# A change to a kernel

A Trainium2 kernel in raw Bass. Each change is traced through the code before it is run; then its result is given, and at the end why.

## The inputs

From the reference program:

~~~python
D_MODEL = 1024
BATCH = 1
SEQ = 256
DEPTH = 2
D_CONV = D_MODEL // 2
D_POOL = D_MODEL // 2
CONV_K = 31
POOL_WINDOWS = (2, 4, 8, 16)
N_POOL_GROUPS = len(POOL_WINDOWS)
POOL_GROUP = D_POOL // N_POOL_GROUPS
POOL_OUT_GROUP = D_MODEL // N_POOL_GROUPS
N_BRANCHES = 2
D_IN = 2 * D_CONV + D_POOL + N_BRANCHES * D_MODEL
N_EXPERT_GROUPS = 4
EXPERTS_PER_GROUP = 8
N_EXPERTS = N_EXPERT_GROUPS * EXPERTS_PER_GROUP
TOP_K = 2
D_EXPERT = D_MODEL // 4
N_MOD = 6
EPS = 1e-6
HEAD_DIM = 64
N_HEADS = D_MODEL // HEAD_DIM
SWA_Q_HEADS = N_HEADS // 2
SWA_KV_HEADS = max(1, SWA_Q_HEADS // 4)
MOBA_HEADS = N_HEADS - SWA_Q_HEADS
SWA_WIDTH = SWA_Q_HEADS * HEAD_DIM
SWA_KV_WIDTH = SWA_KV_HEADS * HEAD_DIM
MOBA_WIDTH = MOBA_HEADS * HEAD_DIM
MIX_WIDTH = SWA_WIDTH + MOBA_WIDTH
IN_COLS = SWA_WIDTH + 2 * SWA_KV_WIDTH + 3 * MOBA_WIDTH
SWA_WINDOW = 128
SWA_BLOCK = 128
MOBA_BLOCK = 256
MOBA_TOPK = 3
MOBA_Q_CHUNK = 128
T5_BUCKETS = 32
T5_MAX_DIST = 128
N_MOD_2 = 9
def setup_inputs(seed=0):
    out = dict(first_inputs(seed))
    for name, value in second_inputs(seed + 1).items():
        if name != "x":
            out[name + "_2"] = value
    return out
def setup_inputs(seed=0):
    import zlib
    import numpy as np
    out = dict(_drawn_inputs(seed))
    spreads = {}
    factors = {'conv_b': 4.547,
     'conv_ln_g': 3.743,
     'conv_ln_b': 7.085,
     'b_conv_out': 5.677,
     'b_router_group': 27.118,
     'b_router_expert': 6.597,
     'mix_b_in_2': 5.396,
     'attn_sinks_2': 4.4,
     'group_gain_2': 7.184,
     'ada_b_2': 2.836}
    for name, (base, spread) in spreads.items():
        noise = np.random.default_rng([zlib.crc32(name.encode()), seed]).standard_normal(out[name].shape)
        drawn = base * np.exp(spread * noise) if base else spread * noise
        out[name] = __import__('jax').numpy.asarray(drawn.astype(out[name].dtype))
    for name, factor in factors.items():
        out[name] = (out[name] * factor).astype(out[name].dtype)
    return out
~~~

## The kernel

This version passes the check below. Parts that the changes do not touch are left out, as marked.

~~~python
import math
from contextlib import ExitStack
import numpy as np
import concourse.bass as bass
from concourse import mybir
F32 = mybir.dt.float32
ALU = mybir.AluOpType
ACT = mybir.ActivationFunctionType
X = mybir.AxisListType.X
P = 128
T = 256
D = 1024
KD = D // P
TH = T // P
# ... lines 15 to 17 left out
KC = DC // P
TAPS = 31
PAD = TAPS - 1
WINDOWS = (2, 4, 8, 16)
UPAD = 16
GRP = 4
EPG = 8
NE = GRP * EPG
NL = GRP + NE
HD = 64
# ... lines 28 to 33 left out
UNITS_FF = 2816 // 256
RING = 4
# ... lines 36 to 41 stand in the diff
UNITS_1 = 48
ADA_2 = [0, 1, 2, 3] + [6 + 2 * i for i in range(8)]
# ... lines 44 to 51 left out
ROWS_2 = dict(ada=(0, 72), pre=(72, 24), post=(96, 24))
NR_2 = 120
ROWS_3 = dict(q=(0, 4), k=(4, 1), qb=(5, 4), kb=(9, 4), gain=(13, 8))
# ... lines 55 to 62 stand in the diff
def build(nc, a, out, scratch):
    with ExitStack() as ctx:
        def sb(name, shape):
            return ctx.enter_context(nc.sbuf_tensor(name, shape, F32))
        def sem(name):
# ... lines 68 to 83 stand in the diff
        invc = sb("invc", [P, KC, UPAD])
        stg = sb("stg", [P, 2, P])
        vec = sb("vec", [P, 2, P])
        mod = sb("mod", [P, 72])
        gs = sb("gs", [P, KD])
        cvec = sb("cvec", [P, 2 * KD])
        fvec = sb("fvec", [P, KD])
        wr = sb("wr", [P, KD, NL])
# ... lines 92 to 99 stand in the diff
            n = int(np.prod(shape))
            v = arena[:, at:at + n]
            if len(shape) == 2:
                v = v.rearrange("p (a b) -> p a b", a=shape[0])
            return v, at + n
        ga, at = carve(0, KD, T)
        gb, at = carve(at, KD, T)
        vpad, at = carve(at, KC, PAD + T)
        cv, at = carve(at, KC, T)
        sg, at = carve(at, KC, T)
# ... lines 110 to 118 stand in the diff
        qb, at = carve(at, 4, T)
        kb, at = carve(at, 4, T)
        vb, at = carve(at, TH, 2 * T)
        yT, at = carve(at, KD, T)
# ... lines 123 to 129 stand in the diff
        first_in, consts, init_t, init_v, bias_w, bias_r, bias_m, out_s, out_e, fin = (
            sem(n) for n in "first_in consts init_t init_v bias_w bias_r bias_m out_s out_e fin".split())
        arrived, all_in, layer_go = sem("arrived"), sem("all_in"), sem("layer_go")
        cleared = [sem(n) for n in NAMES] + [sem(n) for n in ("act_own", "dve_own", "pool_own", "pe_own")]
        S = Named(**{n: s for n, s in zip(NAMES, cleared)})
        act_own, dve_own, pool_own, pe_own = cleared[-4:]
        block = ctx.enter_context(nc.Block())
        class Own:
# ... lines 138 to 142 left out
            def wait(self):
                self.eng.wait_ge(self.s, self.n)
            def link(self, ins):
                self(ins)
                self.wait()
        def turn(blk, l, unit):
            return l * ((UNITS_1, UNITS_2)[blk] // RING) + (0, L * UNITS_1 // RING)[blk] + unit // RING
        def wait_landed(eng, blk, l, unit, extra=0):
            eng.wait_ge(landed[unit % RING], (turn(blk, l, unit) + extra + 1) * 48)
        def boundary(eng, own, n, clears=False):
            eng.drain().then_inc(arrived, 1)
            if clears:
                eng.wait_ge(arrived, (n + 1) * 4)
                eng.sem_inc(all_in, 1)
                first, last = cleared[0].num, cleared[-1].num
# ... lines 158 to 168 left out
        def row(v, blk_rows, name, i=0, n=1):
# ... lines 170 to 173 left out
        def _(sp):
# ... lines 175 to 204 left out
            def ffn_unit(l, f, unit, e, extra=0):
                acquire(1, l, unit, extra)
                for g, w in enumerate((a.ffn_w_gate_2, a.ffn_w_up_2)):
                    send(unit, w3(unit)[:, g], w[bass.ds(l, 1), f, :, bass.ds(e * 256, 256)].rearrange(
# ... lines 209 to 215 stand in the diff
            sp.dma_start(xin, a.x[0].rearrange("(h p) d -> p h d", p=P)).then_inc(first_in, 16)
            sp.dma_start(rt[0:BUCKETS, 0:NH], a.rel_bias_2).then_inc(first_in, 16)
            sp.dma_start(rt[0:BUCKETS, 16:16 + 384], a.bucket_onehot).then_inc(first_in, 16)
            sp.dma_start(gb.rearrange("p k t -> p (k t)")[0:NH, 0:384], a.mask).then_inc(first_in, 16)
            with sp.Fori(0, L) as l:
# ... lines 221 to 225 left out
                def rows(name, src):
                    at, n = ROWS_1[name]
# ... lines 228 to 261 left out
            with sp.Fori(0, L) as l:
# ... lines 263 to 296 left out
                with sp.Fori(0, 2) as i:
                    for j in range(4):
                        ffn_unit(l, 1, FFN_2B + j, i * 4 + j, i)
# ... lines 300 to 306 stand in the diff
        def _(pe):
            own = Own(pe, pe_own)
            mm = nc.tensor.matmul
            def project(dst, wk, rhs, n=KD):
                for k in range(n):
                    last = mm(dst, wk(k), rhs(k), start=(k == 0), stop=(k == n - 1))
                return last
            def hk(k):
# ... lines 315 to 323 left out
            def ada_sum(n, slot, bank):
                pe.wait_ge(S.ada_acc, n + 1)
                for c in range(AC):
                    last = mm(ps[:, bank, c:c + 1], acc[:, slot, c * P:(c + 1) * P], ones[:, 0:1],
                              start=True, stop=True)
                last.then_inc(S.ada_sum, 1)
# ... lines 330 to 355 stand in the diff
            pe.wait_ge(consts, 4)
            pe.transpose(ps[:, 4, 0:24], stg[0:24, 0, :], ident[0:24, 0:24]).then_inc(init_t, 1)
            for k in range(KD):
# ... lines 359 to 365 stand in the diff
               ).then_inc(init_t, 1)
            pe.wait_ge(bias_r, 32)
# ... lines 368 to 376 left out
            with pe.Fori(0, L) as l:
# ... lines 378 to 436 left out
                for j in range(4):
                    pe.wait_ge(S.yb, 2 * j + 2)
                    for c in range(2):
                        at = (2 * j + c) * P
# ... lines 441 to 446 left out
                for j in range(4):
# ... lines 448 to 454 left out
                    if j % 2:
                        pe.wait_ge(S.o_t, j + 1)
                        pe.sem_inc(free[unit % RING], 1)
# ... lines 458 to 461 left out
                    pe.wait_ge(S.h, KD + k + 1)
                for hf in range(TH):
# ... lines 464 to 493 stand in the diff
            with pe.Fori(0, L) as l:
                sum_squares(0)
# ... lines 496 to 501 left out
                for f in range(2):
                    base = UNITS_FF * f
                    units = FFN_2A if f == 0 else [FFN_2B + e for e in range(UNITS_FF)]
                    step = 2 if f == 0 else 1
                    if f:
# ... lines 507 to 526 stand in the diff
                    sum_squares(2)
                    for k in range(KD):
# ... lines 529 to 539 left out
                    for b in range(2):
                        for c in range(2):
                            at = (2 * b + c) * HD
# ... lines 543 to 621 left out
            for hf in range(TH):
                for k in range(KD):
                    at = hf * D + k * P
# ... lines 625 to 628 left out
        def _(eng):
            own = Own(eng, act_own)
            act_ = nc.scalar.activation
            def squares(n, src, ready, first, each=1):
                for k in range(KD):
                    if ready is not None:
                        eng.wait_ge(ready, first + k * each)
                    act_(tA[:, k, :], src(k), ACT.Square).then_inc(S.sq, 1)
            def root(n, width=D, bank=2, cols=T):
                eng.wait_ge(S.sum, n + 1)
                act_(std[:, 0:cols], ps[:, bank, 0:cols], ACT.Sqrt, bias=eps[:, 0:1], scale=1.0 / width
                     ).then_inc(S.std, 1)
            def shift(p, at, mods):
                eng.wait_ge(S.ada_mod, mods)
                for k in range(KD):
                    eng.wait_ge(S.hn, KD * p + k + 1)
# ... lines 645 to 653 stand in the diff
            act_(fvec[:], ps[:, 4, 16:24], ACT.Identity).then_inc(init_v, 1)
            eng.wait_ge(bias_w, 1)
# ... lines 656 to 660 left out
            with eng.Fori(0, L) as l:
# ... lines 662 to 679 left out
                for c in range(KC):
                    eng.wait_ge(S.lnc, c + 1)
                    act_(sg[:, c, :], cv[:, c, :], ACT.Square).then_inc(S.lnq, 1)
                eng.wait_ge(S.ln2, 1)
                act_(std[:, 0:T], ps[:, 7, 0:T], ACT.Sqrt, bias=eps[:, 0:1], scale=1.0 / DC).then_inc(S.lnd, 1)
                for c in range(KC):
                    eng.wait_ge(S.lnz, c + 1)
                    act_(cv[:, c, :], cv[:, c, :], ACT.Silu, bias=row(vA, ROWS_1, "ln_b", c),
                         scale=row(vA, ROWS_1, "ln_g", c)).then_inc(S.lns, 1)
# ... lines 689 to 708 stand in the diff
            boundary(eng, own, L + 1)
            with eng.Fori(0, L) as l:
# ... lines 711 to 713 left out
                for f in range(2):
                    if f:
# ... lines 716 to 724 stand in the diff
                    root(n)
                    if f:
                        continue
                    squares(2, xk, S.xp, 1)
# ... lines 729 to 739 left out
                    for i in range(NH + 3):
# ... lines 741 to 751 left out
                        if 0 <= t < NH:
# ... lines 753 to 755 left out
                            act_(pt[:, t % 2, :], ps[:, 6 + t % 2, 0:384], ACT.Identity).then_inc(S.pt, 1)
                        t = i - 3
                        if t >= 0 and t % 2:
                            eng.wait_ge(S.pv, t + 1)
                            act_(yT[:, t // 2, :], ps[:, t // 2 % 2, 0:T], ACT.Identity).then_inc(S.y, 1)
                    squares(3, lambda k: yT[:, k, :], S.y, 1)
                    root(3, DC, 2, 2 * T)
                    squares(4, lambda k: ps[:, 4 + k // 2, k % 2 * T:k % 2 * T + T], S.mm, 9 + 8, 0)
                    root(4)
# ... lines 765 to 771 stand in the diff
            v_ = nc.vector
            own = Own(eng, dve_own)
            def ada_unit(blk, l, unit, n, slot, cond, extra=0):
                wait_landed(eng, blk, l, unit, extra)
# ... lines 776 to 787 left out
            def ada_mod(n, bias_at, bank):
                eng.wait_ge(S.ada_sum, n + 1)
                v_.tensor_tensor(mod[:, bass.ds(n * AC, AC)], ps[:, bank, 0:AC], vA[:, bass.ds(n * AC + bias_at, AC)],
                                 ALU.add).then_inc(S.ada_mod, 1)
            def invert(n, cols=T):
                eng.wait_ge(S.std, n + 1)
                v_.reciprocal(rstd[:, 0:cols], std[:, 0:cols]).then_inc(S.rstd, 1)
            def normalize(n, p, scale_at, gain):
                own.link(v_.scalar_tensor_tensor(gs[:], mod[:, scale_at:scale_at + KD], 1.0, gain, ALU.add, ALU.mult))
                eng.wait_ge(S.rstd, n + 1)
# ... lines 798 to 806 stand in the diff
                own(v_.tensor_copy(vB[:, 0:n_b], ps[:, 4, 128:128 + n_b]))
                own.wait()
            v_.memset(ones[:], 1.0).then_inc(consts, 1)
# ... lines 810 to 826 left out
            with eng.Fori(0, L) as l:
# ... lines 828 to 907 left out
                wa, wb = rt[:, 106:108], rt[:, 108:110]
                og = rt[:, 112:120].rearrange("p (h n) -> p h n", h=TH)
                o1, o2, tin, cand = (rt[:, 120 + 16 * i:136 + 16 * i].rearrange("p (h n) -> p h n", h=TH)
                                     for i in range(4))
# ... lines 912 to 918 stand in the diff
                    own.link(v_.tensor_tensor(tmp, values, wide(top, n), ALU.is_equal))
                    for hf in range(TH):
                        own(v_.scalar_tensor_tensor(tmp[:, hf, :], tmp[:, hf, :], -64.0, iota[:, 0:n],
                                                    ALU.mult, ALU.add))
                    own.wait()
# ... lines 924 to 940 left out
                own.wait()
                own.link(v_.tensor_reduce(tin, sel.rearrange("p h g e -> p h e g"), X, ALU.add))
                own.link(v_.tensor_reduce(m1, tin, X, ALU.max))
                first_of(o1, tin, m1, c1, cand, EPG)
                own.link(v_.scalar_tensor_tensor(tin, o1, -3e38, tin, ALU.mult, ALU.add))
# ... lines 946 to 980 stand in the diff
                                            mod[:, 40 + k:41 + k], x[:, k, :], ALU.mult, ALU.add)
                boundary(eng, own, l + 1, clears=True)
            invert(0)
            eng.wait_ge(S.rstd, 1)
# ... lines 985 to 987 left out
            with eng.Fori(0, L) as l:
                def mod2(n):
                    ada_mod(n, 0, 3)
                def post(n, j, factor, gate_at, ready=None):
# ... lines 992 to 994 left out
                    eng.wait_ge(S.rstd, n + 1)
                    for k in range(KD):
                        v_.scalar_tensor_tensor(h[:, k, :], ps[:, 4 + k // 2, k % 2 * T:k % 2 * T + T],
                                                gs[:, k:k + 1], rstd[:, 0:T], ALU.mult, ALU.mult
                                                ).then_inc(S.post, 1)
# ... lines 1000 to 1006 stand in the diff
                    mod2(u)
                eng.wait_ge(S.ada_mod, 3)
                normalize(0, 0, 8, vA[:, 72:80])
                for f in range(2):
                    base = UNITS_FF * f
# ... lines 1012 to 1031 stand in the diff
                    if f:
                        continue
                    invert(2)
                    normalize(2, 1, 32, vA[:, 80:88])
                    eng.wait_ge(S.qk, 3)
# ... lines 1037 to 1044 left out
                    for i in range(NH + 1):
                        if i < NH:
                            st = stat[:, i % 4, :]
                            bank = ps[:, 4 + i % 2, :]
# ... lines 1049 to 1081 left out
        def _(eng):
            g_ = nc.gpsimd
# ... lines 1084 to 1087 left out
            own.wait()
            g_.affine_select(out=ident[:], in_=ident[:], compare_op=ALU.not_equal, fill=1.0, base=0,
                             pattern=[[-1, P]], channel_multiplier=1).then_inc(consts, 1)
            g_.affine_select(out=tmp, in_=tmp, compare_op=ALU.not_equal, fill=1.0, base=-(P - 1),
                             pattern=[[1, P]], channel_multiplier=1).then_inc(consts, 1)
            for g, w in enumerate(WINDOWS):
# ... lines 1094 to 1101 stand in the diff
                eng.wait_ge(S.upad, 1)
                own(g_.memset(w1[:, :, 0:UPAD], 0.0))
                own(g_.memset(w2[:, :, 0:UPAD], 0.0))
                eng.wait_ge(S.ev, 4)
                src = upad
                for s in range(KC):
                    dst = (w1, w2)[s % 2]
                    own.wait()
                    own(g_.tensor_tensor(dst[:, s:, 1 << s:], src[:, s:, 1 << s:], src[:, s:, 0:UPAD + T - (1 << s)],
                                         ALU.add))
                    src = dst
# ... lines 1113 to 1117 left out
                own.wait()
                g_.tensor_tensor(w1[:, :, UPAD:], w1[:, :, UPAD:], upad[:, :, UPAD:], ALU.subtract
                                 ).then_inc(S.pooled, 1)
                for j in range(4):
# ... lines 1122 to 1127 stand in the diff
                for n in range(3):
                    for k in range(KD):
                        eng.wait_ge(S.post, KD * n + k + 1)
                        g_.tensor_tensor(x[:, k, :], x[:, k, :], h[:, k, :], ALU.add).then_inc(S.xp, 1)
# ... lines 1132 to 1164 left out
~~~

## The check

Each version is built for the chip and then run in the instruction-level simulator with its race detector on. The run must end, and the outputs must be finite and agree with the reference within bounds. A version can fail by a data race, a semaphore race, a deadlock, NaN or inf, wrong values, a read of memory that it has not written, or a refusal by the build. The simulator fills memory that was never written with NaN and refuses most reads of bytes that still belong to an earlier tile.

## Change 1, to the kernel above

~~~diff
--- before.py
+++ after.py
@@ -36,6 +36,10 @@
 BUF = 3 * KD * 256
 COLS = 768
 AC = COLS // P
+ARENA = 10560
+SLOTS = 2 * T
+NARROW = 64
+HGW = SLOTS + T
 ADA_1 = [0, 1, 2, 4, 6, 8, 10, 12]
 WIN_1 = [3, 5, 7, 9, 11]
 BRANCH_1, OUT_1, EXPERT_1 = 13, [14, 15], 16
@@ -55,8 +59,8 @@
 NR_3 = 21
 SMALL_1, SMALL_2 = 13, 14
 NAMES = ("vec_t vec ada_acc ada_sum ada_mod sq sum std rstd hn h proj ev v conv ln1 lnc lnq ln2 lnd lnr lnz lns "
-         "upad pooled yb_t yb ya_t ya mix o_t xm log_t log ada_part lexp comb_t comb row_t row "
-         "gu sil prod cb act down xe mm qk vv S sc nm e p T pt pv y yn post xp end").split()
+         "upad pooled yb_t yb ya_t ya mix o_t xm log_t log ada_part lexp pad ht_t ht sel rank route gath_t gath "
+         "wt_t wt yt_t yt gu sil act down yev scat xe mm qk vv S sc nm e p T pt pv y yn post xp end").split()
 class Named(dict):
     def __getattr__(self, name):
         return self[name]
@@ -68,16 +72,15 @@
             return ctx.enter_context(nc.semaphore(name))
         ring = sb("ring", [P, RING, BUF])
         x = sb("x", [P, KD, T])
-        h = sb("h", [P, KD, T])
-        tA = sb("tA", [P, KD, T])
-        arena = sb("arena", [P, 10560])
-        silu = sb("silu", [P, 2, T])
-        prod = sb("prod", [P, 2, 2, T])
+        arena = sb("arena", [P, ARENA + 2 * KD * T])
+        h = arena[:, ARENA:ARENA + KD * T].rearrange("p (k t) -> p k t", k=KD)
+        tA = arena[:, ARENA + KD * T:].rearrange("p (k t) -> p k t", k=KD)
+        silu = sb("silu", [P, 2, 2, T])
         act = sb("act", [P, 2, 2, T])
         bias = sb("bias", [P, NH, T])
         acc = sb("acc", [P, 2, COLS])
         std = sb("std", [P, 2 * T])
-        rstd = sb("rstd", [P, 2 * T])
+        rstd = std
         ident = sb("ident", [P, P])
         ones = sb("ones", [P, P])
         eps = sb("eps", [P, 1])
@@ -92,8 +95,10 @@
         rb = sb("rb", [P, NL])
         vbias = sb("vbias", [P, 640])
         sinks = sb("sinks", [P, SWA])
-        rt = sb("rt", [P, 640])
-        iota = sb("iota", [P, EPG])
+        rt = sb("rt", [P, 664])
+        iota = sb("iota", [P, SLOTS])
+        before = sb("before", [P, P])
+        starts = ctx.enter_context(nc.sbuf_tensor("starts", [1, NE + 1], mybir.dt.int32))
         stat = sb("stat", [P, 4, 8])
         ps = ctx.enter_context(nc.psum_tensor("ps", [P, 8, 512], F32))
         def carve(at, *shape):
@@ -110,9 +115,16 @@
         upad, at = carve(at, KC, UPAD + T)
         w1, at = carve(at, KC, UPAD + T)
         w2, at = carve(at, KC, UPAD + T)
-        assert at <= 10560
-        comb_row = arena[0:1, 0:NE * T]
-        comb_t = arena[0:NE, NE * T:NE * T + T]
+        assert at <= ARENA
+        hg, at = carve(0, KD, HGW)
+        gsel, w_at = carve(at, TH, SLOTS)
+        wsel, _ = carve(w_at, TH, SLOTS)
+        yg, at = carve(at, KD, HGW)
+        wselT, at = carve(at, SLOTS // P, T)
+        assert at <= ARENA + 2 * KD * T
+        gsel2, _ = carve(w_at + TH * SLOTS, TH, SLOTS)
+        ytok, _ = carve(0, SLOTS // P, D)
+        htok = tA.rearrange("p k t -> p (k t)").rearrange("p (h d) -> p h d", h=TH)
         qa, at = carve(0, 4, T)
         ka, at = carve(at, 1, T)
         va, at = carve(at, TH, P)
@@ -123,7 +135,7 @@
         sc, at = carve(at, 4, 384)
         pr, at = carve(at, 4, 384)
         pt, at = carve(at, 2, 384)
-        assert at <= 10560
+        assert at <= ARENA
         landed = [sem(f"landed{i}") for i in range(RING)]
         free = [sem(f"free{i}") for i in range(RING)]
         small = [sem("small1"), sem("small2")]
@@ -209,7 +221,7 @@
                         "a (k p) n -> p (a k) n", p=P))
                 send(unit, wdown(unit), a.ffn_w_down_2[bass.ds(l, 1), f, bass.ds(e * 256, 256), :].rearrange(
                     "a (k p) n -> p (a k) n", p=P))
-            xin = tA[:].rearrange("p k t -> p (k t)").rearrange("p (h d) -> p h d", h=TH)
+            xin = tA.rearrange("p k t -> p (k t)").rearrange("p (h d) -> p h d", h=TH)
             sp.dma_start(stg[0:8, 0, :], a.c[0].rearrange("(k p) -> k p", p=P)).then_inc(first_in, 16)
             sp.dma_start(stg[8:16, 0, :], a.c_2[0].rearrange("(k p) -> k p", p=P)).then_inc(first_in, 16)
             sp.dma_start(stg[16:24, 0, :], a.final_norm_g.rearrange("(k p) -> k p", p=P)).then_inc(first_in, 16)
@@ -300,7 +312,7 @@
                 for e in range(8, UNITS_FF):
                     ffn_unit(l, 1, FFN_2B + e, e)
             sp.wait_ge(out_e, 4)
-            otile = tA[:].rearrange("p k t -> p (k t)").rearrange("p (h d) -> p h d", h=TH)
+            otile = tA.rearrange("p k t -> p (k t)").rearrange("p (h d) -> p h d", h=TH)
             sp.dma_start(out[0].rearrange("(h p) d -> p h d", p=P), otile).then_inc(fin, 16)
             sp.wait_ge(fin, 16)
         @block.tensor
@@ -330,26 +342,59 @@
             def vectors(n_a, n_b):
                 pe.transpose(ps[:, 4, 0:n_a], stg[0:n_a, 0, :], ident[0:n_a, 0:n_a])
                 pe.transpose(ps[:, 4, 128:128 + n_b], stg[0:n_b, 1, :], ident[0:n_b, 0:n_b]).then_inc(S.vec_t, 1)
-            def gate_up(blk, l, unit, extra, base):
-                wait_landed(pe, blk, l, unit, extra)
+            def gate_up(unit, banks, n, rhs):
                 w = w3(unit)
-                for c in range(2):
-                    if base is not None:
-                        pe.wait_ge(S.prod, base + c)
-                    for g in range(2):
-                        last = project(ps[:, c, g * T:(g + 1) * T], lambda k: w[:, g, k, c * P:(c + 1) * P], hk)
-                    last.then_inc(S.gu, 1)
-            def down(unit, slot, count, first=False, final=False):
-                pe.wait_ge(S.act, count)
+                for k in range(KD):
+                    r = rhs(k)
+                    for c in range(2):
+                        for g in range(2):
+                            last = mm(ps[:, banks + c, g * n:(g + 1) * n], w[:, g, k, c * P:(c + 1) * P], r,
+                                      start=(k == 0 and g == 0), stop=(k == KD - 1), skip_group_check=True)
+                last.then_inc(S.gu, 1)
+            def down(unit, slot, n, out_at, first, final):
                 w = wdown(unit)
                 for d in range(KD):
+                    bank, col, opens = out_at(d)
                     for c in range(2):
-                        last = mm(ps[:, 4 + d // 2, d % 2 * T:d % 2 * T + T], w[:, c, d * P:(d + 1) * P],
-                                  act[:, slot, c, :], start=(first and c == 0 and d % 2 == 0),
+                        last = mm(ps[:, bank, col:col + n], w[:, c, d * P:(d + 1) * P],
+                                  act[:, slot, c, 0:n], start=(first and c == 0 and opens),
                                   stop=(final and c == 1), skip_group_check=True)
                 last.then_inc(S.down, 1)
-                pe.wait_ge(S.down, count)
+            def free_after(s, count, unit):
+                pe.wait_ge(s, count)
                 pe.sem_inc(free[unit % RING], 1)
+            def by_pairs(d):
+                return 4 + d // 2, d % 2 * T, d % 2 == 0
+            def experts(l, n):
+                narrow = n == NARROW
+                def up(unit, extra, slot, e):
+                    wait_landed(pe, 0, l, unit, extra)
+                    at = pe.value_load(starts[0:1, bass.ds(e, 1)], min_val=0, max_val=SLOTS)
+                    gate_up(unit, 2 * slot, n, lambda k: hg[:, k, bass.ds(at, n)])
+                def dn(unit, slot, e):
+                    pe.wait_ge(S.act, e + 1)
+                    place = (lambda d: (4 + slot, d * n, d == 0)) if narrow else by_pairs
+                    down(unit, slot, n, place, True, True)
+                    free_after(S.down, e + 1, unit)
+                up(EXPERT_1, 0, 0, 0)
+                up(EXPERT_1 + 1, 0, 1, 1)
+                dn(EXPERT_1, 0, 0)
+                for e in range(1, 3):
+                    pe.wait_ge(S.act, e)
+                    up(EXPERT_1 + e + 1, 0, (e + 1) % 2, e + 1)
+                    if not narrow:
+                        pe.wait_ge(S.yev, e)
+                    elif e >= 2:
+                        pe.wait_ge(S.yev, e - 1)
+                    dn(EXPERT_1 + e, e % 2, e)
+                with pe.Fori(0, (NE - 4) // 4) as i:
+                    for j in range(4):
+                        pe.wait_ge(S.act, i * 4 + 3 + j)
+                        up(EXPERT_1 + 4 + j, i, j % 2, i * 4 + 4 + j)
+                        pe.wait_ge(S.yev, i * 4 + (2 if narrow else 3) + j)
+                        dn(EXPERT_1 + 3 + j, (3 + j) % 2, i * 4 + 3 + j)
+                pe.wait_ge(S.yev, NE - 2 if narrow else NE - 1)
+                dn(EXPERT_1 + NE - 1, (NE - 1) % 2, NE - 1)
             for b in free[:3]:
                 pe.sem_inc(b, 1)
             pe.wait_ge(first_in, 16 * 7)
@@ -359,7 +404,7 @@
                 for hf in range(TH):
                     at = k * T + hf * P
                     last = pe.transpose(ps[:, at // 512, at % 512:at % 512 + P],
-                                        tA[:].rearrange("p k t -> p (k t)")[:, hf * D + k * P:hf * D + (k + 1) * P],
+                                        tA.rearrange("p k t -> p (k t)")[:, hf * D + k * P:hf * D + (k + 1) * P],
                                         ident[:])
             last.then_inc(init_t, 1)
             mm(ps[0:NH, 5, 0:384], rt[0:BUCKETS, 0:NH], rt[0:BUCKETS, 16:400], start=True, stop=True
@@ -464,30 +509,60 @@
                     last = project(ps[:, 4, hf * NL:(hf + 1) * NL], lambda k: h[:, k, hf * P:(hf + 1) * P],
                                    lambda k: wr[:, k, :])
                 last.then_inc(S.log_t, 1)
-                gate_up(0, l, EXPERT_1, 0, None)
-                gate_up(0, l, EXPERT_1 + 1, 0, 1)
-                pe.wait_ge(S.comb_t, 1)
                 for hf in range(TH):
-                    last = pe.transpose(ps[0:NE, 5, hf * P:(hf + 1) * P], rt[:, 400 + hf * NE:400 + (hf + 1) * NE],
-                                        ident[:])
-                last.then_inc(S.row_t, 1)
-                def combine_row(slot, e):
-                    mm(ps[:, 2 + slot, 0:T], ones[0:1, :], comb_row[:, bass.ds(e * T, T)], start=True, stop=True
-                       ).then_inc(S.cb, 1)
-                pe.wait_ge(S.row, 16)
-                combine_row(0, 0)
-                combine_row(1, 1)
-                down(EXPERT_1, 0, 1, first=True)
-                with pe.Fori(0, (NE - 4) // 4) as i:
-                    for j in range(4):
-                        gate_up(0, l, EXPERT_1 + 2 + j, i, i * 8 + 2 * j + 3)
-                        combine_row(j % 2, i * 4 + j + 2)
-                        down(EXPERT_1 + 1 + j, (1 + j) % 2, i * 4 + j + 2)
-                for e in range(NE - 3, NE):
-                    if e + 1 < NE:
-                        gate_up(0, l, EXPERT_1 + e + 1, 0, 2 * e + 1)
-                        combine_row((e + 1) % 2, e + 1)
-                    down(EXPERT_1 + e, e % 2, e + 1, final=(e == NE - 1))
+                    for k in range(KD):
+                        at = hf * D + k * P
+                        last = pe.transpose(ps[:, at // 512, at % 512:at % 512 + P], h[:, k, hf * P:(hf + 1) * P],
+                                            ident[:])
+                        if k % 4 == 3:
+                            last.then_inc(S.ht_t, 1)
+                pe.wait_ge(S.sel, 1)
+                chose = rt[:, 400:464].rearrange("p (h n) -> p h n", h=TH)
+                mm(ps[:, 4, 0:NE], before[:], chose[:, 0, :], start=True, stop=True)
+                mm(ps[:, 4, NE:2 * NE], before[:], chose[:, 1, :], start=True, stop=False)
+                mm(ps[:, 4, NE:2 * NE], ones[:], chose[:, 0, :], start=False, stop=True)
+                mm(ps[:, 4, 2 * NE:3 * NE], ones[:], chose[:, 0, :], start=True, stop=False)
+                mm(ps[:, 4, 2 * NE:3 * NE], ones[:], chose[:, 1, :], start=False, stop=True).then_inc(S.rank, 1)
+                pe.wait_ge(S.ht, 4)
+                pe.wait_ge(S.route, 1)
+                for k in range(KD):
+                    if k >= 4:
+                        pe.wait_ge(S.gath, k - 3)
+                    for hf in range(TH):
+                        last = mm(ps[:, k % 4, :], htok[:, hf, k * P:(k + 1) * P], gsel[:, hf, :],
+                                  start=(hf == 0), stop=(hf == TH - 1))
+                    last.then_inc(S.gath_t, 1)
+                pe.wait_ge(S.route, 2)
+                for blk in range(SLOTS // P):
+                    for hf in range(TH):
+                        last = pe.transpose(ps[:, 6 + blk // 2, blk % 2 * T + hf * P:blk % 2 * T + (hf + 1) * P],
+                                            wsel[:, hf, blk * P:(blk + 1) * P], ident[:])
+                last.then_inc(S.wt_t, 1)
+                pe.wait_ge(S.gath, KD)
+                pe.wait_ge(S.pad, 1)
+                pe.wait_ge(S.wt, 2)
+                most = pe.value_load(starts[0:1, NE:NE + 1], min_val=0, max_val=T)
+                with pe.If(most > NARROW):
+                    experts(l, T)
+                with pe.Else():
+                    experts(l, NARROW)
+                pe.wait_ge(S.yev, NE)
+                for blk in range(SLOTS // P):
+                    for d in range(KD):
+                        j = 2 * blk + d // 4
+                        if d % 4 == 0 and blk >= 2:
+                            pe.wait_ge(S.yt, j - 3)
+                        last = pe.transpose(ps[:, j % 4, d % 4 * P:(d % 4 + 1) * P], yg[:, d, blk * P:(blk + 1) * P],
+                                            ident[:])
+                        if d % 4 == 3:
+                            last.then_inc(S.yt_t, 1)
+                for blk in range(SLOTS // P):
+                    for d in range(KD):
+                        pe.wait_ge(S.yt, 2 * blk + 1 + d // 4)
+                        bank, col, opens = by_pairs(d)
+                        last = mm(ps[:, bank, col:col + T], ytok[:, blk, d * P:(d + 1) * P], wselT[:, blk, :],
+                                  start=(blk == 0 and opens), stop=(blk == SLOTS // P - 1), skip_group_check=True)
+                last.then_inc(S.scat, 1)
                 boundary(pe, own, l + 1)
             sum_squares(0)
             boundary(pe, own, L + 1)
@@ -507,20 +582,29 @@
                         sum_squares(5)
                     for k in range(KD):
                         pe.wait_ge(S.h, 16 * f + k + 1)
-                    pe.wait_ge(S.vec, 1)
-                    gate_up(1, l, units[0], 0, None)
-                    gate_up(1, l, units[1], 0, 2 * base + 1)
-                    down(units[0], base % 2, base + 1, first=True)
+                    def up(unit, extra=0):
+                        wait_landed(pe, 1, l, unit, extra)
+                        gate_up(unit, 0, T, hk)
+                    def dn(unit, slot, count, first=False, final=False):
+                        pe.wait_ge(S.act, count)
+                        down(unit, slot, T, by_pairs, first, final)
+                        free_after(S.down, count, unit)
+                    up(units[0])
+                    pe.wait_ge(S.act, base + 1)
+                    up(units[1])
+                    dn(units[0], base % 2, base + 1, first=True)
                     with pe.Fori(0, 2) as i:
                         for j in range(4):
-                            gate_up(1, l, units[2 + j], i * step, i * 8 + 2 * (base + j) + 3)
-                            down(units[1 + j], (base + 1 + j) % 2, i * 4 + base + j + 2)
+                            pe.wait_ge(S.act, i * 4 + base + j + 2)
+                            up(units[2 + j], i * step)
+                            dn(units[1 + j], (base + 1 + j) % 2, i * 4 + base + j + 2)
                             if f == 0:
                                 pe.wait_ge(S.ada_mod, i * 4 + j + 4)
                                 ada_sum(i * 4 + j + 4, j % 2, 3)
-                    gate_up(1, l, units[10], 0, 2 * (base + 9) + 1)
-                    down(units[9], (base + 9) % 2, base + 10)
-                    down(units[10], (base + 10) % 2, base + 11, final=True)
+                    pe.wait_ge(S.act, base + 10)
+                    up(units[10])
+                    dn(units[9], (base + 9) % 2, base + 10)
+                    dn(units[10], (base + 10) % 2, base + 11, final=True)
                     sum_squares(1 if f == 0 else 6)
                     if f:
                         continue
@@ -645,9 +729,27 @@
                     act_(h[:, k, :], h[:, k, :], ACT.Identity, bias=mod[:, at + k:at + k + 1]).then_inc(S.h, 1)
             def xk(k):
                 return x[:, k, :]
-            def silu_chunk(c, count):
+            def gate_silu(slot, banks, n, count):
                 eng.wait_ge(S.gu, count)
-                act_(silu[:, c, :], ps[:, c, 0:T], ACT.Silu).then_inc(S.sil, 1)
+                act_(silu[:, slot, :, 0:n], ps[:, banks:banks + 2, 0:n], ACT.Silu).then_inc(S.sil, 1)
+            def experts(n):
+                narrow = n == NARROW
+                def store(slot, e, count):
+                    at = eng.value_load(starts[0:1, bass.ds(e, 1)], min_val=0, max_val=SLOTS)
+                    eng.wait_ge(S.down, count)
+                    if narrow:
+                        src = ps[:, 4 + slot, :].rearrange("p (d n) -> p d n", d=KD)
+                    else:
+                        src = ps[:, 4:8, :].rearrange("p b (d n) -> p (b d) n", d=2)
+                    act_(yg[:, :, bass.ds(at, n)], src, ACT.Identity).then_inc(S.yev, 1)
+                gate_silu(0, 0, n, 1)
+                with eng.Fori(0, (NE - 2) // 2) as i:
+                    for j in range(2):
+                        gate_silu(1 - j, 2 * (1 - j), n, i * 2 + 2 + j)
+                        store(j, i * 2 + j, i * 2 + 1 + j)
+                gate_silu(1, 2, n, NE)
+                store(0, NE - 2, NE - 1)
+                store(1, NE - 1, NE)
             eng.wait_ge(init_t, 1)
             act_(cvec[:], ps[:, 4, 0:16], ACT.Silu).then_inc(init_v, 1)
             eng.wait_ge(init_v, 1)
@@ -689,20 +791,31 @@
                 squares(1, xk, S.xm, 1)
                 root(1, bank=6)
                 shift(1, 24, 6)
+                for j in range(4):
+                    eng.wait_ge(S.ht_t, j + 1)
+                    act_(tA.rearrange("p k t -> p (k t)")[:, j * 512:(j + 1) * 512], ps[:, j, :], ACT.Identity
+                         ).then_inc(S.ht, 1)
                 eng.wait_ge(S.log, 1)
                 act_(rt[:, 80:88], rt[:, 72:80], ACT.Exp).then_inc(S.lexp, 1)
                 eng.wait_ge(S.log, 2)
                 act_(rt[:, 90:92], rt[:, 88:90], ACT.Exp).then_inc(S.lexp, 1)
-                for e in range(2):
-                    for c in range(2):
-                        silu_chunk(c, 2 * e + c + 1)
-                eng.wait_ge(S.row_t, 1)
-                act_(comb_t, ps[0:NE, 5, 0:T], ACT.Identity).then_inc(S.comb, 1)
-                eng.wait_ge(S.comb, 1)
-                eng.dma_start(comb_row, comb_t).then_inc(S.row, 16)
-                with eng.Fori(2, NE) as i:
-                    for c in range(2):
-                        silu_chunk(c, i * 2 + c + 1)
+                for k in range(KD):
+                    eng.wait_ge(S.gath_t, k + 1)
+                    act_(hg[:, k, 0:SLOTS], ps[:, k % 4, :], ACT.Identity).then_inc(S.gath, 1)
+                eng.wait_ge(S.wt_t, 1)
+                for j in range(2):
+                    act_(wselT.rearrange("p b t -> p (b t)")[:, j * 512:(j + 1) * 512], ps[:, 6 + j, :], ACT.Identity
+                         ).then_inc(S.wt, 1)
+                most = eng.value_load(starts[0:1, NE:NE + 1], min_val=0, max_val=T)
+                with eng.If(most > NARROW):
+                    experts(T)
+                with eng.Else():
+                    experts(NARROW)
+                eng.wait_ge(S.yt_t, 1)
+                for j in range(2 * SLOTS // P):
+                    eng.wait_ge(S.yt_t, j + 1)
+                    act_(ytok.rearrange("p b d -> p (b d)")[:, j * 512:(j + 1) * 512], ps[:, j % 4, :], ACT.Identity
+                         ).then_inc(S.yt, 1)
                 boundary(eng, own, l + 1)
             squares(0, xk, None, 0)
             root(0)
@@ -716,9 +829,11 @@
                         squares(5, xk, S.xp, 9)
                         root(5)
                         shift(2, 48, 12)
-                    with eng.Fori(0, UNITS_FF) as i:
-                        for c in range(2):
-                            silu_chunk(c, i * 2 + 2 * UNITS_FF * f + c + 1)
+                    base = UNITS_FF * f
+                    gate_silu(base % 2, 0, T, base + 1)
+                    with eng.Fori(0, UNITS_FF // 2) as i:
+                        for j in range(2):
+                            gate_silu((base + 1 + j) % 2, 0, T, i * 2 + base + j + 2)
                     eng.wait_ge(S.down, UNITS_FF * (f + 1))
                     n = 6 * f + (1 - f)
                     squares(n, lambda k: ps[:, 4 + k // 2, k % 2 * T:k % 2 * T + T], None, 0)
@@ -765,7 +880,7 @@
                 boundary(eng, own, l + L + 2)
             for j in range(4):
                 eng.wait_ge(out_s, j + 1)
-                act_(tA[:].rearrange("p k t -> p (k t)")[:, j * 512:(j + 1) * 512], ps[:, j, :], ACT.Identity
+                act_(tA.rearrange("p k t -> p (k t)")[:, j * 512:(j + 1) * 512], ps[:, j, :], ACT.Identity
                      ).then_inc(out_e, 1)
         @block.vector
         def _(eng):
@@ -798,9 +913,12 @@
                 for k in range(KD):
                     v_.scalar_tensor_tensor(h[:, k, :], x[:, k, :], gs[:, k:k + 1], rstd[:, 0:T], ALU.mult, ALU.mult
                                             ).then_inc(S.hn, 1)
-            def product(dst, c, count):
+            def product(slot, banks, n, count):
                 eng.wait_ge(S.sil, count)
-                v_.tensor_tensor(dst, silu[:, c, :], ps[:, c, T:2 * T], ALU.mult).then_inc(S.prod, 1)
+                if not isinstance(count, int) or count >= 3:
+                    eng.wait_ge(S.down, count - 2)
+                v_.tensor_tensor(act[:, slot, :, 0:n], silu[:, slot, :, 0:n], ps[:, banks:banks + 2, n:2 * n],
+                                 ALU.mult).then_inc(S.act, 1)
             def copy_vectors(n_a, n_b):
                 eng.wait_ge(S.vec_t, 1)
                 own(v_.tensor_copy(vA[:, 0:n_a], ps[:, 4, 0:n_a]))
@@ -912,7 +1030,11 @@
                 cm8 = rt[:, 184:200].rearrange("p (h n) -> p h n", h=TH)
                 cg = rt[:, 200:208].rearrange("p (h n) -> p h n", h=TH)
                 sel = rt[:, 208:272].rearrange("p (h g e) -> p h g e", h=TH, g=GRP)
-                comb = rt[:, 400:464].rearrange("p (h g e) -> p h g e", h=TH, g=GRP)
+                ma, mb_, mab = (rt[:, 272 + 64 * i:336 + 64 * i].rearrange("p (h n) -> p h n", h=TH)
+                                for i in range(3))
+                pos = rt[:, 464:528].rearrange("p (h n) -> p h n", h=TH)
+                sa, sb_ = rt[:, 528:560], rt[:, 560:560 + 48]
+                pa, pb_ = rt[:, 608:610], rt[:, 610:612]
                 def wide(v, n):
                     return v.unsqueeze(2).to_broadcast([P, TH, n])
                 def first_of(dst, values, top, c, tmp, n):
@@ -946,35 +1068,65 @@
                 own.link(v_.tensor_reduce(m2, tin, X, ALU.max))
                 v_.tensor_tensor(d2, m2, m1, ALU.subtract).then_inc(S.log, 1)
                 first_of(o2, tin, m2, c2, cand, EPG)
+                grid = [P, TH, GRP, EPG]
+                for m, o in ((ma, o1), (mb_, o2)):
+                    own(v_.tensor_tensor(m.rearrange("p h (g e) -> p h g e", g=GRP), o.unsqueeze(2).to_broadcast(grid),
+                                         og.unsqueeze(3).to_broadcast(grid), ALU.mult))
+                own.wait()
+                v_.tensor_tensor(mab, ma, mb_, ALU.add).then_inc(S.sel, 1)
                 eng.wait_ge(S.lexp, 2)
                 own.link(v_.tensor_reduce(gsum, eg.rearrange("p (h n) -> p h n", h=TH), X, ALU.add))
                 own.link(v_.scalar_tensor_tensor(wa, e2, 1.0, gsum, ALU.add, ALU.mult))
                 own.link(v_.reciprocal(wa, wa))
                 own.link(v_.tensor_tensor(wb, wa, e2, ALU.mult))
+                eng.wait_ge(S.rank, 1)
+                counts = ps[:, 4, 2 * NE:3 * NE]
+                steps = [rt[:, 612:660], rt[:, 560:608]]
+                for t in steps:
+                    own(v_.memset(t[:, 0:16], 0.0))
+                own.link(v_.tensor_copy(steps[0][:, 16:48], counts))
+                for i in range(5):
+                    src, dst = steps[i % 2], steps[1 - i % 2]
+                    own.link(v_.tensor_tensor(dst[:, 16:48], src[:, 16:48], src[:, 16 - (1 << i):48 - (1 << i)],
+                                              ALU.add))
+                own(v_.tensor_reduce(rt[:, 660:661], counts, X, ALU.max))
+                own.link(v_.tensor_tensor(sa, steps[1][:, 16:48], counts, ALU.subtract))
+                own(v_.tensor_copy(starts[0:1, 0:NE], sa[0:1, :]))
+                own(v_.tensor_copy(starts[0:1, NE:NE + 1], rt[0:1, 660:661]))
+                own.link(v_.tensor_tensor(pos, ps[:, 4, 0:2 * NE].rearrange("p (h n) -> p h n", h=TH),
+                                          sa.unsqueeze(1).to_broadcast([P, TH, NE]), ALU.add))
+                for m, p in ((ma, pa), (mb_, pb_)):
+                    own.link(v_.tensor_tensor(m, m, pos, ALU.mult))
+                    own.link(v_.tensor_reduce(p, m, X, ALU.add))
                 for hf in range(TH):
-                    own.link(v_.tensor_scalar(cm8[:, hf, :], o1[:, hf, :], wa[:, hf:hf + 1], None, ALU.mult))
-                    own.link(v_.scalar_tensor_tensor(cm8[:, hf, :], o2[:, hf, :], wb[:, hf:hf + 1], cm8[:, hf, :],
-                                                     ALU.mult, ALU.add))
+                    own.link(v_.tensor_scalar(wsel[:, hf, :], iota[:], pa[:, hf:hf + 1], None, ALU.is_equal))
+                    last = v_.scalar_tensor_tensor(gsel[:, hf, :], iota[:], pb_[:, hf:hf + 1], wsel[:, hf, :],
+                                                   ALU.is_equal, ALU.add)
+                    if hf == 0:
+                        own(last)
+                last.then_inc(S.route, 1)
+                eng.wait_ge(S.route, 1)
                 for hf in range(TH):
-                    for g in range(GRP):
-                        last = v_.tensor_scalar(comb[:, hf, g, :], cm8[:, hf, :], og[:, hf, g:g + 1], None, ALU.mult)
-                last.then_inc(S.comb_t, 1)
-                def expert(slot, c2_, e, held=True):
-                    for c in range(2):
-                        product(prod[:, slot, c, :], c, c2_ + c + 1)
-                    eng.wait_ge(S.prod, c2_ + 2)
-                    eng.wait_ge(S.cb, e + 1)
-                    if held:
-                        eng.wait_ge(S.down, e - 1)
-                    v_.tensor_tensor(act[:, slot], prod[:, slot],
-                                     ps[:, 2 + slot, 0:T].unsqueeze(1).to_broadcast([P, 2, T]), ALU.mult
-                                     ).then_inc(S.act, 1)
-                expert(0, 0, 0, False)
-                expert(1, 2, 1, False)
-                with eng.Fori(1, NE // 2) as i:
-                    for j in range(2):
-                        expert(j, i * 4 + 2 * j, i * 2 + j)
-                eng.wait_ge(S.down, NE)
+                    own.link(v_.tensor_scalar(gsel2[:, hf, :], iota[:], pb_[:, hf:hf + 1], wb[:, hf:hf + 1],
+                                              ALU.is_equal, ALU.mult))
+                    own.link(v_.tensor_scalar(wsel[:, hf, :], iota[:], pa[:, hf:hf + 1], wa[:, hf:hf + 1],
+                                              ALU.is_equal, ALU.mult))
+                    last = v_.tensor_tensor(wsel[:, hf, :], wsel[:, hf, :], gsel2[:, hf, :], ALU.add)
+                    if hf == 0:
+                        own(last)
+                last.then_inc(S.route, 1)
+                def experts(n):
+                    for e in range(2):
+                        product(e, 2 * e, n, e + 1)
+                    with eng.Fori(1, NE // 2) as i:
+                        for j in range(2):
+                            product(j, 2 * j, n, i * 2 + j + 1)
+                most = eng.value_load(starts[0:1, NE:NE + 1], min_val=0, max_val=T)
+                with eng.If(most > NARROW):
+                    experts(T)
+                with eng.Else():
+                    experts(NARROW)
+                eng.wait_ge(S.scat, 1)
                 eng.wait_ge(S.ada_mod, 8)
                 for k in range(KD):
                     v_.scalar_tensor_tensor(x[:, k, :], ps[:, 4 + k // 2, k % 2 * T:k % 2 * T + T],
@@ -1000,7 +1152,6 @@
                 ada_unit(1, l, ADA_2[0], 0, 0, KD)
                 invert(0)
                 copy_vectors(NR_2, NR_3)
-                v_.memset(iota[:, 0:1], 0.0).then_inc(S.vec, 1)
                 mod2(0)
                 for u in range(1, 4):
                     ada_unit(1, l, ADA_2[u], u, u % 2, KD)
@@ -1012,20 +1163,13 @@
                     if f:
                         invert(5)
                         normalize(5, 2, 56, vA[:, 88:96])
-                    def ffn(e, slot):
-                        if not isinstance(e, int) or e >= 2:
-                            eng.wait_ge(S.down, e - 1)
-                        for c in range(2):
-                            product(act[:, slot, c, :], c, e * 2 + c + 1)
-                        eng.wait_ge(S.prod, e * 2 + 2)
-                        eng.sem_inc(S.act, 1)
-                    for e in range(3):
-                        ffn(base + e, (base + e) % 2)
+                    for e in range(base, base + 3):
+                        product(e % 2, 0, T, e + 1)
                     with eng.Fori(0, 2) as i:
                         for j in range(4):
                             if f == 0:
                                 ada_unit(1, l, ADA_2[4 + j], i * 4 + 4 + j, j % 2, KD, i * 2)
-                            ffn(i * 4 + base + 3 + j, (base + 3 + j) % 2)
+                            product((base + 3 + j) % 2, 0, T, i * 4 + base + 4 + j)
                             if f == 0:
                                 mod2(i * 4 + 4 + j)
                     post(1 if f == 0 else 6, 2 * f, 0.5, 16 + 48 * f)
@@ -1094,8 +1238,10 @@
                 own.link(g_.memset(invc[:, g, :], 1.0 / w))
                 for t in range(w - 1):
                     own(g_.memset(invc[:, g, t:t + 1], 1.0 / (t + 1)))
-            for e in range(EPG):
-                own(g_.memset(iota[:, e:e + 1], float(e)))
+            own(g_.iota(iota[:], [[1, SLOTS]], base=0, channel_multiplier=0, allow_small_or_imprecise_dtypes=True))
+            own.link(g_.memset(before[:], 1.0))
+            own(g_.affine_select(out=before[:], in_=before[:], compare_op=ALU.is_gt, fill=0.0, base=0,
+                                 pattern=[[1, P]], channel_multiplier=-1))
             boundary(eng, own, 0)
             with eng.Fori(0, L) as l:
                 g_.memset(upad[:, :, 0:UPAD], 0.0).then_inc(S.upad, 1)
@@ -1122,6 +1268,8 @@
                     eng.wait_ge(S.ya, 2 * j + 2)
                     g_.tensor_tensor(ga[:, 2 * j:2 * j + 2, :], ga[:, 2 * j:2 * j + 2, :], gb[:, 2 * j:2 * j + 2, :],
                                      ALU.add).then_inc(S.mix, 1)
+                eng.wait_ge(S.o_t, 4)
+                g_.memset(hg[:, :, SLOTS:], 0.0).then_inc(S.pad, 1)
                 boundary(eng, own, l + 1)
             boundary(eng, own, L + 1)
             with eng.Fori(0, L) as l:
~~~

### Trace

**Step 1. Hunks in order.**
- Constants: ARENA 10560, SLOTS 512, NARROW 64, HGW 768.
- NAMES: prod, cb, comb_t, comb, row_t, row go; pad, ht_t, ht, sel, rank, route, gath_t, gath, wt_t, wt, yt_t, yt, yev, scat come.
- Buffers: `h` and `tA` become arena views, `rstd = std`, `prod` goes, `silu` becomes [P,2,2,T]; `rt` grows, `iota` widens, `before` and `starts` are new.
- Carves: hg, gsel, wsel, yg, wselT, gsel2, ytok, htok.
- PE: new gate_up/down/experts, a routing section on banks 0-7, reworked FFN calls.
- ACT: gate_silu, store, copies. DVE: product, ranks, selectors; the S.vec memset goes. Pool: iota, before, pad memset.

**Step 2. Space and overlays.** Floats per partition: silu +512, prod -1024, rstd -512, rt +24, iota +504, before +128, starts +33, which is -335. SBUF use shrinks.
Arena offsets: hg 0..6144; gsel ..7168; wsel ..8192; gsel2 ..9216; yg 6144..12288; wselT 12288..13312; h 10560..12608; tA/htok 12608..14656; ytok 0..4096.
- wselT lies on htok's head. ACT writes it after `wt_t`, which PE signals after all gather matmuls; matmuls complete in program order, so htok has been read.
- yg lies on gsel, wsel, gsel2 and h. Its first store follows S.down, after those PE reads.
- ytok lies on hg. It is written after `yt_t`, after every expert matmul.

**Step 3. The Pool pad against old arena users.** `eng.wait_ge(S.o_t, 4)` precedes `g_.memset(hg[:, :, SLOTS:], 0.0)`, whose bytes fall in ga, gb, vpad and cv. PE waits `S.o_t, j + 1` before it frees the out-projection ring slot, so 4 follows the matmuls that consume the mixed result. Pool's read of gb precedes S.mix. The consuming lines are left out, but the printed order covers the rest. PE waits `S.pad` before experts.

**Step 4. `rstd = std`.** Can a later `root` overwrite std while DVE still uses rstd? Normalization reads feed hn, then h, then matmuls and the next squares. In post, each rstd read increments S.post; Pool adds and increments xp; ACT squares each xp chunk before the next sum. root(4) waits sums over `S.mm, 17`, downstream of the yT normalization. Q/K lines are left out. Every visible chain orders the overwrite.

**Step 5. Routing arithmetic.** `before` keeps j - p > 0, so `before.T @ chose` counts earlier tokens; the second half adds `ones @ chose[:,0]`. Third region: totals on every partition. Each start=True clears the bank's written bits, but the earlier column group is already complete; within a region the second matmul has start=False.
Prefix: shifts 1,2,4,8,16 alternate 612..660 and 560..608; after five trips the result is in steps[1]. Zero heads of 16 cover the shift of 16. `sa` is exclusive.
The rt ranges ma 272, mb 336, mab 400, pos 464, sa 528, pa 608, pb 610, max 660 do not collide. Is o2 complete when read at once? `first_of(o1...)` is likewise followed directly by a reader of o1, and its printed middle ends in `own.wait()`; its last line is unseen. `pos` and the prefix copy take one PSUM tensor each, as VectorE needs.

**Step 6. Selectors.** In the first loop, hf=0 gsel goes through `own(last)`, and hf=1's link waits for it; hf=1 raises route to 1. `eng.wait_ge(S.route, 1)` guards overwriting wsel. Then wsel holds wa and wb at the two slots; the hf=1 links cover hf=0, and route 2 follows. gsel is untouched, so PE may gather meanwhile.
`starts` is written before `pos` links, hence before route. PE loads it after route 2, ACT after wt_t, DVE after its own links.

**Step 7. Gather and transposes.** PE fills banks 0-3 after S.h, which follows the x updates that read PSUM. ht 4 precedes the gather; k=4 waits gath 1, k=7 waits gath 4, so each bank has been drained. wselT uses banks 6 and 7: block 3 goes to bank 7 columns 256..511, matching `j*512`. Rank matmuls wait S.sel, which follows the logit reads of bank 4. ACT copies ht before exp, but sel needs no lexp, so no cycle appears.

**Step 8. Experts.** Expert 0 uses banks 0,1; expert 1 banks 2,3. up(e) waits act >= e-1: up(2) waits 1, up(4) waits 3, up(31) at i=6, j=3 waits 30. Product e-2 has then finished with these banks and with silu's slot.
gate_up sets start only at k=0,g=0; g=1's first write finds clear bits and overwrites, by the has_written rule. down opens a bank at even d, or at d=0 when narrow.
Wide dn(e) waits yev e; narrow waits yev e-1, its bank parity. ACT: 15 trips store experts 0..29 and silu through expert 30, then silu 31, stores 30 and 31. PE's dn(3) wide needs store 2, which needs gu 4 and down 3; both are earlier. Product count=3 waits down 1. Last: down 32, yev 32. No cycle.

**Step 9. Overlapping yg windows.** Store e writes n columns from its start; the next overwrites the surplus. Wide: dn(e+1) waits yev e+1, ordering the stores by semaphore. Narrow: dn(e+1) waits only yev e, so store e and e+1 are ordered by ACT's queue alone. The Trainium skill calls ScalarE strict FIFO and shows same-engine read-after-write as unsafe; it does not say that two writes are. This suspicion stays partly open, and only if the largest count is at most 64.
Coverage: counts sum to 512 and each is at most n, so columns 0..511 are written. The last window reaches at most 768 = HGW, and hg reads likewise hit zeros.

**Step 10. Scatter.** Transposes j=4..7 wait yt 1..4; ytok column `j*512` equals blk*1024 + (d//4)*512. Scatter waits yt 2*blk+1+d//4, opens banks 4-7 at blk 0 even d, after yev 32. DVE waits scat 1.

**Step 11. FFN and the removed S.vec.** Bank 4 could be overwritten while DVE copies vectors. The first down waits S.act, and that product follows `copy_vectors` with its `own.wait()` on DVE. Counts: up(units[2+j]) waits act base+2+j, so banks 0,1 are free; ACT makes 1+10 silus; DVE 3+8 products. f=1, count 12 waits down 10. act slots alternate on both sides. Left-out waits on block-2 S.vec cannot be checked.

**Step 12. Weighing.** No printed line yields a certain fault. The riskiest new access is the narrow store into yg over its predecessor's surplus; ACT's FIFO closes it for values, while a strict race check might object. Dynamic loads inside If/Fori are a smaller build risk. The forecast is a pass, with a data race as the main alternative.

Verdict before the run: it passes the check (chance of passing: 70 in 100).

### Result

The version failed with a data race.

~~~text
RaceCondition: Single-core race (core 0)
WRITE(arena) without proper synchronization with prior op WRITE(arena) which is Activation instruction #78, but this WRITE is only synchronized with Activation instructions through #77.
Prior Instruction I-5462 : ACT Activation out=[dt.float32@arena_set:R[Activation_tmp_5460][[14656, 128], [768, 8], [1, 64]]] in=[dt.float32@ps_set+2048:[[4096, 128], [1, 512]], 0, 1, 0] func=ActivationFunctionType.Identity  update:S[yev]++1
Current Instruction I-5487 : ACT Activation out=[dt.float32@arena_set:R[Activation_tmp_5485][[14656, 128], [768, 8], [1, 64]]] in=[dt.float32@ps_set+2560:[[4096, 128], [1, 512]], 0, 1, 0] func=ActivationFunctionType.Identity  update:S[yev]++1
~~~

## Trying a fix

Step 9 found this. I-5462 (#78, bank 4 at +2048) and I-5487 (bank 5 at +2560) are adjacent narrow stores, 64 columns wide in `yg`. The later write is synchronized only through #77. `store` must wait for the preceding `yev`, which also covers both slots and every trip.

~~~diff
--- before.py
+++ after.py
@@ -738,4 +738,5 @@
                     at = eng.value_load(starts[0:1, bass.ds(e, 1)], min_val=0, max_val=SLOTS)
                     eng.wait_ge(S.down, count)
+                    eng.wait_ge(S.yev, e)
                     if narrow:
                         src = ps[:, 4 + slot, :].rearrange("p (d n) -> p d n", d=KD)
~~~

Before store e, yev must reach e, so all earlier stores have completed and surplus columns are overwritten in a proven order. Those e increments come from earlier ACT stores alone, so no cycle arises; e = 0 passes at once. The wide path gains only a wait that PE already implies. The remaining risks are the zero-valued register wait on the first trip and a later race in left-out lines that this failure hid. Chance of passing: 77 in 100.

The patched version passed the check.

The run confirms the cause and both bets of the forecast: the wait with e = 0 in a register passes, and no later race showed. The patch cures the fault. In the narrow path each store now starts only after the one before it has completed; in the wide path `dn(e)` already waits for `S.yev` e, so no order is added there. No other printed place needs the wait. The patched version was not run on a chip.

## Why change 1 failed

The message gives the rule: queue order alone does not synchronize two ACT writes, so a later write to the same bytes needs a wait or an explicit drain that proves the earlier one complete. Before the change no such stores existed: every expert's down projection accumulated in PSUM banks 4 to 7.

The Trainium skill calls ScalarE strict FIFO and says that back-to-back ACTIVATEs overlap, so whether this pair would do harm on a chip is unclear.

The trace in hindsight. Step 9 left the suspicion "partly open", and step 12 then wrote "ACT's FIFO closes it for values". That took issue order as completion order. The same sentence conceded that "a strict race check might object", yet the forecast stayed a pass, although the check includes a race detector and step 9 itself had recalled that a same-engine dependency can be unsafe.

The printed code showed the gap. The loops wait for `S.yev` at `i * 4 + (2 if narrow else 3) + j`, one store short in the narrow branch, and no wait on `S.yev` stood in `store`. The doubt "only if the largest count is at most 64" concerned which branch runs; 512 slots over 32 experts average 16, which made narrow plausible. Step 12 named a data race only as the main alternative; it should have forecast the race.

Step 2 was incomplete: wselT at 12288..13312 also covers the tail of h, 12288..12608, besides htok. PE's h reads come before `wt_t`, so it does no harm. The build risk that step 12 named for dynamic loads did not occur; the patched version keeps them.

To carry over. When stores on one engine other than PE write overlapping windows with no drain between them, count which completion each store's waits prove; if they do not reach an earlier store whose bytes this one also writes, the race detector objects, whatever the queue order.
